# Broadcasting the mLSTM gate rows across partitions through DRAM instead of by selector matmuls

A Trainium2 kernel in Tile, reviewed for correctness before it was run.

## The reference

~~~python
import math
import jax, jax.numpy as jnp
from jax import lax
import numpy as np
D_MODEL = 4096
BATCH = 1
SEQ = 256
DEPTH = 1
MEM_LEN = 256
SWA_HEADS = 16
SWA_KV_HEADS = 4
SWA_HEAD_DIM = 128
WINDOW = 128
BLOCK = 128
M_HEADS = 4
M_QK_DIM = 128
M_V_DIM = 256
M_CHUNK = 128
CONV_WIDTH = 4
X_HEADS = 4
X_HEAD_DIM = 256
NUM_BUCKETS = 32
MAX_DISTANCE = 128
SWA_W = SWA_HEADS * SWA_HEAD_DIM
SWA_KV_W = SWA_KV_HEADS * SWA_HEAD_DIM
M_QK_W = M_HEADS * M_QK_DIM
M_V_W = M_HEADS * M_V_DIM
X_W = X_HEADS * X_HEAD_DIM
MIX_W = SWA_W + M_V_W + X_W
IN_SPLITS = (
    SWA_W, SWA_KV_W, SWA_KV_W, SWA_W,
    M_QK_W, M_QK_W, M_V_W, M_HEADS, M_HEADS, M_V_W, M_V_W,
    X_W, X_W,
)
IN_W = sum(IN_SPLITS)
DEEPNORM_ALPHA = (2.0 * DEPTH) ** 0.25
DEEPNORM_BETA = (8.0 * DEPTH) ** -0.25
LN_EPS = 1e-5
HEAD_NORM_EPS = 1e-6
kernel_name = "hymba_swa_mlstm_memxattn_deepnorm"
def _split_points(sizes):
    pts, acc = [], 0
    for s in sizes[:-1]:
        acc += s
        pts.append(acc)
    return pts
def layer_norm(x, g, b):
    xf = x.astype(jnp.float32)
    mu = jnp.mean(xf, axis=-1, keepdims=True)
    var = jnp.mean(jnp.square(xf - mu), axis=-1, keepdims=True)
    return (xf - mu) * lax.rsqrt(var + LN_EPS) * g.astype(jnp.float32) + b.astype(jnp.float32)
def t5_bucket(dist):
    max_exact = NUM_BUCKETS // 2
    is_small = dist < max_exact
    ratio = jnp.maximum(dist, max_exact).astype(jnp.float32) / max_exact
    large = max_exact + (jnp.log(ratio) / math.log(MAX_DISTANCE / max_exact)
                         * (NUM_BUCKETS - max_exact)).astype(jnp.int32)
    large = jnp.minimum(large, NUM_BUCKETS - 1)
    return jnp.where(is_small, dist, large)
def causal_depthwise_conv(x, w, b):
    c = x.shape[-1]
    y = lax.conv_general_dilated(
        x, w[:, None, :].astype(x.dtype), window_strides=(1,),
        padding=((CONV_WIDTH - 1, 0),),
        dimension_numbers=("NWC", "WIO", "NWC"),
        feature_group_count=c)
    return y + b.astype(x.dtype)
def swa_attention(q, k, v, rel_bias, sinks):
    B, S = q.shape[0], q.shape[1]
    nb = S // BLOCK
    G = SWA_HEADS // SWA_KV_HEADS
    q = q.reshape(B, nb, BLOCK, SWA_KV_HEADS, G, SWA_HEAD_DIM)
    k = k.reshape(B, nb, BLOCK, SWA_KV_HEADS, SWA_HEAD_DIM)
    v = v.reshape(B, nb, BLOCK, SWA_KV_HEADS, SWA_HEAD_DIM)
    shift = lambda t: jnp.concatenate([jnp.zeros_like(t[:, :1]), t[:, :-1]], axis=1)
    kk = jnp.concatenate([shift(k), k], axis=2)
    vv = jnp.concatenate([shift(v), v], axis=2)
    s = jnp.einsum("bnqkgd,bnskd->bnkgqs", q, kk).astype(jnp.float32) * (SWA_HEAD_DIM ** -0.5)
    qi = jnp.arange(BLOCK, dtype=jnp.int32)[:, None]
    si = jnp.arange(2 * BLOCK, dtype=jnp.int32)[None, :]
    dist = qi + BLOCK - si
    in_win = (dist >= 0) & (dist < WINDOW)
    first = (jnp.arange(nb) == 0)[:, None, None]
    valid = in_win[None] & ~(first & (si < BLOCK)[None])
    bucket = t5_bucket(jnp.clip(dist, 0, MAX_DISTANCE - 1))
    bias = rel_bias[bucket].astype(jnp.float32)
    bias = bias.transpose(2, 0, 1).reshape(SWA_KV_HEADS, G, BLOCK, 2 * BLOCK)
    s = jnp.where(valid[None, :, None, None], s + bias, -jnp.inf)
    sink = sinks.astype(jnp.float32).reshape(SWA_KV_HEADS, G)[None, None, :, :, None, None]
    m = jnp.maximum(jnp.max(s, axis=-1, keepdims=True), sink)
    p = jnp.exp(s - m)
    denom = jnp.sum(p, axis=-1, keepdims=True) + jnp.exp(sink - m)
    o = jnp.einsum("bnkgqs,bnskd->bnqkgd", (p / denom).astype(vv.dtype), vv)
    return o.reshape(B, S, SWA_W)
def mlstm_chunkwise(q, k, v, i_pre, f_pre):
    B, S = q.shape[0], q.shape[1]
    nc, L = S // M_CHUNK, M_CHUNK
    to_chunks = lambda t: jnp.moveaxis(
        t.astype(jnp.float32).reshape((B, nc, L) + t.shape[2:]), 3, 1)
    q = to_chunks(q)
    k = to_chunks(k) * (M_QK_DIM ** -0.5)
    v = to_chunks(v)
    log_i = to_chunks(i_pre)
    log_f = jax.nn.log_sigmoid(to_chunks(f_pre))
    b = jnp.cumsum(log_f, axis=-1)
    g = b[..., -1]
    a = g[..., None] - b + log_i
    m_loc = jnp.max(a, axis=-1)
    w = jnp.exp(a - m_loc[..., None])
    C_loc = jnp.einsum("bhclv,bhcld->bhcvd", w[..., None] * v, k)
    n_loc = jnp.einsum("bhcl,bhcld->bhcd", w, k)
    def step(carry, xs):
        C, n, m = carry
        g_c, m_l, C_l, n_l = xs
        m_new = jnp.maximum(g_c + m, m_l)
        sp = jnp.exp(g_c + m - m_new)
        sl = jnp.exp(m_l - m_new)
        C_new = sp[..., None, None] * C + sl[..., None, None] * C_l
        n_new = sp[..., None] * n + sl[..., None] * n_l
        return (C_new, n_new, m_new), (C, n, m)
    init = (jnp.zeros((B, M_HEADS, M_V_DIM, M_QK_DIM), jnp.float32),
            jnp.zeros((B, M_HEADS, M_QK_DIM), jnp.float32),
            jnp.zeros((B, M_HEADS), jnp.float32))
    xs = (jnp.moveaxis(g, 2, 0), jnp.moveaxis(m_loc, 2, 0),
          jnp.moveaxis(C_loc, 2, 0), jnp.moveaxis(n_loc, 2, 0))
    _, (C_prev, n_prev, m_prev) = lax.scan(step, init, xs)
    C_prev = jnp.moveaxis(C_prev, 0, 2)
    n_prev = jnp.moveaxis(n_prev, 0, 2)
    m_prev = jnp.moveaxis(m_prev, 0, 2)
    causal = jnp.tril(jnp.ones((L, L), dtype=bool))
    D = b[..., :, None] - b[..., None, :] + log_i[..., None, :]
    D = jnp.where(causal, D, -jnp.inf)
    inter = b + m_prev[..., None]
    m_t = jnp.maximum(inter, jnp.max(D, axis=-1))
    Sm = jnp.einsum("bhctd,bhcsd->bhcts", q, k) * jnp.exp(D - m_t[..., None])
    w_inter = jnp.exp(inter - m_t)
    num = (jnp.einsum("bhcts,bhcsv->bhctv", Sm, v)
           + w_inter[..., None] * jnp.einsum("bhctd,bhcvd->bhctv", q, C_prev))
    den = jnp.sum(Sm, axis=-1) + w_inter * jnp.einsum("bhctd,bhcd->bhct", q, n_prev)
    h = num / jnp.maximum(jnp.abs(den), jnp.exp(-m_t))[..., None]
    return jnp.moveaxis(h, 1, 3).reshape(B, S, M_HEADS, M_V_DIM)
def setup_inputs(seed: int = 0) -> dict:
    key = jax.random.key(seed)
    ks = jax.random.split(key, 14)
    f32 = jnp.float32
    x = jax.random.normal(ks[0], (BATCH, SEQ, D_MODEL), f32)
    mem = jax.random.normal(ks[1], (BATCH, MEM_LEN, D_MODEL), f32)
    w_in = jax.random.normal(ks[2], (D_MODEL, IN_W), f32) * D_MODEL ** -0.5
    conv_w = jax.random.normal(ks[3], (CONV_WIDTH, 2 * M_QK_W), f32) * CONV_WIDTH ** -0.5
    conv_b = 0.01 * jax.random.normal(ks[4], (2 * M_QK_W,), f32)
    b_i = 0.1 * jax.random.normal(ks[5], (M_HEADS,), f32)
    b_f = 3.0 + 3.0 * jax.random.uniform(ks[6], (M_HEADS,), f32)
    m_norm_g = 1.0 + 0.02 * jax.random.normal(ks[7], (M_V_W,), f32)
    rel_bias = 0.1 * jax.random.normal(ks[8], (NUM_BUCKETS, SWA_HEADS), f32)
    sinks = jax.random.normal(ks[9], (SWA_HEADS,), f32)
    w_mem_kv = jax.random.normal(ks[10], (D_MODEL, 2 * X_W), f32) * D_MODEL ** -0.5
    w_out = jax.random.normal(ks[11], (MIX_W, D_MODEL), f32) * (MIX_W ** -0.5) * DEEPNORM_BETA
    ln_g = 1.0 + 0.02 * jax.random.normal(ks[12], (D_MODEL,), f32)
    ln_b = 0.02 * jax.random.normal(ks[13], (D_MODEL,), f32)
    return {"x": x, "mem": mem, "w_in": w_in, "conv_w": conv_w, "conv_b": conv_b,
            "b_i": b_i, "b_f": b_f, "m_norm_g": m_norm_g, "rel_bias": rel_bias,
            "sinks": sinks, "w_mem_kv": w_mem_kv, "w_out": w_out,
            "ln_g": ln_g, "ln_b": ln_b}
def reference(x, mem, w_in, conv_w, conv_b, b_i, b_f, m_norm_g, rel_bias, sinks,
              w_mem_kv, w_out, ln_g, ln_b):
    B, S, _ = x.shape
    for _layer in range(DEPTH):
        proj = jnp.einsum("bsd,de->bse", x, w_in)
        (a_q, a_k, a_v, a_z, m_q, m_k, m_v, m_i, m_f, m_o, m_z, c_q, c_z) = jnp.split(
            proj, _split_points(IN_SPLITS), axis=-1)
        a_out = swa_attention(
            a_q.reshape(B, S, SWA_HEADS, SWA_HEAD_DIM),
            a_k.reshape(B, S, SWA_KV_HEADS, SWA_HEAD_DIM),
            a_v.reshape(B, S, SWA_KV_HEADS, SWA_HEAD_DIM),
            rel_bias, sinks)
        a_out = a_out.astype(jnp.float32) * jax.nn.silu(a_z.astype(jnp.float32))
        qk = jax.nn.silu(causal_depthwise_conv(jnp.concatenate([m_q, m_k], axis=-1), conv_w, conv_b))
        mq, mk = jnp.split(qk, [M_QK_W], axis=-1)
        i_pre = m_i.astype(jnp.float32) + b_i.astype(jnp.float32)
        f_pre = m_f.astype(jnp.float32) + b_f.astype(jnp.float32)
        h = mlstm_chunkwise(
            mq.reshape(B, S, M_HEADS, M_QK_DIM), mk.reshape(B, S, M_HEADS, M_QK_DIM),
            m_v.reshape(B, S, M_HEADS, M_V_DIM), i_pre, f_pre)
        h = jax.nn.sigmoid(m_o.astype(jnp.float32)).reshape(B, S, M_HEADS, M_V_DIM) * h
        mu = jnp.mean(h, axis=-1, keepdims=True)
        var = jnp.mean(jnp.square(h - mu), axis=-1, keepdims=True)
        h = (h - mu) * lax.rsqrt(var + HEAD_NORM_EPS) * m_norm_g.astype(jnp.float32).reshape(M_HEADS, M_V_DIM)
        m_out = h.reshape(B, S, M_V_W) * jax.nn.silu(m_z.astype(jnp.float32))
        mkv = jnp.einsum("bmd,de->bme", mem, w_mem_kv)
        mem_k, mem_v = jnp.split(mkv, [X_W], axis=-1)
        mem_k = mem_k.reshape(B, MEM_LEN, X_HEADS, X_HEAD_DIM)
        mem_v = mem_v.reshape(B, MEM_LEN, X_HEADS, X_HEAD_DIM)
        cs = jnp.einsum("bqhd,bmhd->bhqm", c_q.reshape(B, S, X_HEADS, X_HEAD_DIM),
                        mem_k).astype(jnp.float32) * (X_HEAD_DIM ** -0.5)
        cp = jax.nn.softmax(cs, axis=-1)
        c_out = jnp.einsum("bhqm,bmhd->bqhd", cp.astype(mem_v.dtype), mem_v).reshape(B, S, X_W)
        c_out = c_out.astype(jnp.float32) * jax.nn.silu(c_z.astype(jnp.float32))
        mix = jnp.concatenate([a_out, m_out, c_out], axis=-1).astype(x.dtype)
        y = jnp.einsum("bse,ed->bsd", mix, w_out)
        x = layer_norm(DEEPNORM_ALPHA * x.astype(jnp.float32) + y.astype(jnp.float32),
                       ln_g, ln_b).astype(x.dtype)
    return x
_first_inputs = setup_inputs
def setup_inputs(seed=0):
    import zlib
    import numpy as np
    out = dict(_first_inputs(seed))
    spreads = {}
    factors = {'mem': 3.723,
     'conv_b': 8.0,
     'b_i': 8.0,
     'm_norm_g': 8.0,
     'rel_bias': 8.0,
     'sinks': 8.0,
     'w_mem_kv': 3.749,
     'ln_g': 2.879,
     'ln_b': 2.879}
    for name, (base, spread) in spreads.items():
        noise = np.random.default_rng([zlib.crc32(name.encode()), seed]).standard_normal(out[name].shape)
        drawn = base * np.exp(spread * noise) if base else spread * noise
        out[name] = __import__('jax').numpy.asarray(drawn.astype(out[name].dtype))
    for name, factor in factors.items():
        out[name] = (out[name] * factor).astype(out[name].dtype)
    return out
_narrow_inputs = setup_inputs
def setup_inputs(seed=0):
    out = dict(_narrow_inputs(seed))
    wider = {'b_i': 12.0, 'm_norm_g': 6.54, 'rel_bias': 6.82, 'sinks': 5.89, 'ln_g': 3.24, 'ln_b': 3.24}
    for name, times in wider.items():
        mean = out[name].mean()
        out[name] = (mean + times * (out[name] - mean)).astype(out[name].dtype)
    return out
_drawn_inputs = setup_inputs
def setup_inputs(seed=0):
    import zlib
    import numpy as np
    out = dict(_drawn_inputs(seed))
    spreads = {}
    factors = {'b_i': 3.985}
    for name, (base, spread) in spreads.items():
        noise = np.random.default_rng([zlib.crc32(name.encode()), seed]).standard_normal(out[name].shape)
        drawn = base * np.exp(spread * noise) if base else spread * noise
        out[name] = __import__('jax').numpy.asarray(drawn.astype(out[name].dtype))
    for name, factor in factors.items():
        out[name] = (out[name] * factor).astype(out[name].dtype)
    return out
~~~

## The kernel before

This version passed the check below.

~~~python
import math
from collections import deque
from contextlib import ExitStack
from functools import partial
import concourse.bass as bass
import concourse.tile as tile
from concourse import mybir
from concourse._compat import with_exitstack
F32 = mybir.dt.float32
F32R = mybir.dt.float32r
AF = mybir.ActivationFunctionType
ALU = mybir.AluOpType
AX = mybir.AxisListType
P = 128
D = 4096
T = 256
KT = D // P
NEG = -1.0e30
ALPHA = 2.0 ** 0.25
LN_EPS = 1e-5
HEAD_NORM_EPS = 1e-6
LOOK = 2
HELD = 8
WARM = 4
QS = 128 ** -0.5
XS = 256 ** -0.5
A_Q, A_K, A_V, A_Z = 0, 2048, 2560, 3072
M_Q, M_K, M_V, M_I, M_F, M_O, M_Z = 5120, 5632, 6144, 7168, 7172, 7176, 8200
C_Q, C_Z = 9224, 10248
K_ORDER = list(range(16, 24)) + list(range(24, 32)) + list(range(0, 16))
@with_exitstack
def hybrid_layer(ctx, tc, t, out):
    nc = tc.nc
    PSUM = bass.MemoryType.PSUM
    const = ctx.enter_context(tc.tile_pool(name="const", bufs=1))
    unit = ctx.enter_context(tc.tile_pool(name="unit", bufs=34))
    raws = ctx.enter_context(tc.tile_pool(name="raws", bufs=4))
    his = ctx.enter_context(tc.tile_pool(name="his", bufs=3))
    los = ctx.enter_context(tc.tile_pool(name="los", bufs=3))
    half = ctx.enter_context(tc.tile_pool(name="half", bufs=6))
    quarter = ctx.enter_context(tc.tile_pool(name="quarter", bufs=6))
    small = ctx.enter_context(tc.tile_pool(name="small", bufs=2))
    dram = ctx.enter_context(tc.tile_pool(name="dram", bufs=1, space=bass.MemoryType.DRAM))
    acc = ctx.enter_context(tc.tile_pool(name="acc", bufs=4, space=PSUM))
    att = ctx.enter_context(tc.tile_pool(name="att", bufs=4, space=PSUM))
    def U(name, shape=(P, 4, 256), dt=F32):
        return unit.tile(list(shape), dt, name=name, tag="u")
    def H(name, shape=(P, 2, 256), dt=F32):
        return half.tile(list(shape), dt, name=name, tag="h")
    def Q(name, shape=(P, T), dt=F32):
        return quarter.tile(list(shape), dt, name=name, tag="q")
    def psum(name, shape, pool=None):
        pool = pool or att
        tl = pool.tile([P, 512], F32, name=name, tag="acc" if pool is acc else "att")
        n = 1
        for s in shape[1:]:
            n *= s
        v = tl[: shape[0], :n]
        if len(shape) == 3:
            v = v.rearrange("p (a b) -> p a b", a=shape[1])
        elif len(shape) == 4:
            v = v.rearrange("p (a b c) -> p a b c", a=shape[1], b=shape[2])
        return v
    wr, wc, wv = t["w_rows"], t["w_cols"], t["w_mv"]
    stream, ready, stages = deque(), deque(), deque()
    clock = [0, 0]
    posts = []
    def split(hi, lo, raw):
        nc.scalar.copy(hi, raw)
        nc.vector.tensor_tensor(lo, raw, hi.bitcast(F32), op=ALU.subtract)
    def raw_tile():
        return raws.tile([P, 1024], F32, name="raw", tag="raw")
    def act_tile(c):
        return U(f"act{c}", (P, 2, 2, 256), F32R)
    def load_act(src, dst, c):
        raw = raw_tile()
        nc.sync.dma_start(raw, src[:, c * 1024:(c + 1) * 1024])
        for u in range(2):
            a = act_tile(u)
            split(a[:, :, 0], a[:, :, 1],
                  raw[:, u * 512:(u + 1) * 512].rearrange("p (a b) -> p a b", a=2))
            dst.append(a)
    def w_tiles(pool):
        if pool == "unit":
            return [U(nm, (P, 1024), F32R) for nm in ("hiu", "lou")]
        return [his.tile([P, 1024], F32R, name="hi", tag="hi"),
                los.tile([P, 1024], F32R, name="lo", tag="lo")]
    def load_w(src, shape, pool=""):
        n = shape[0] * shape[1]
        hi, lo = w_tiles(pool)
        raw = raw_tile()
        nc.sync.dma_start(raw[:, :n], src)
        split(hi[:, :n], lo[:, :n], raw[:, :n])
        return [v[:, :n].rearrange("p (a b) -> p a b", a=shape[0]) for v in (hi, lo)]
    def load_first(act, dst, w):
        ra, rw = raw_tile(), raw_tile()
        hi, lo = w_tiles("")
        a = [act_tile(0), act_tile(1)]
        for k in range(4):
            r = ra[:, k * 256:(k + 1) * 256]
            nc.sync.dma_start(r, act[:, k * 256:(k + 1) * 256])
            split(a[k // 2][:, k % 2, 0], a[k // 2][:, k % 2, 1], r)
            if k < 2:
                s = slice(k * 512, (k + 1) * 512)
                nc.sync.dma_start(rw[:, s], w[:, s])
                split(hi[:, s], lo[:, s], rw[:, s])
        dst.extend(a)
        ready.append([v.rearrange("p (a b) -> p a b", a=2) for v in (hi, lo)])
    def fetch(look=LOOK):
        while stream and len(ready) <= look:
            item = stream.popleft()
            if item[0] == "act":
                load_act(*item[1:])
            elif item[0] == "first":
                load_first(*item[1:])
            else:
                ready.append(load_w(*item[1:]))
        return ready.popleft()
    def later(fn, gap=2):
        stages.append((fn, gap, clock[0]))
    def after(*fns):
        posts.extend((clock[0] + 1 + i, fn) for i, fn in enumerate(fns))
    def pump():
        clock[0] += 1
        due = [p for p in posts if p[0] <= clock[0]]
        posts[:] = [p for p in posts if p[0] > clock[0]]
        for _, fn in due:
            fn()
        while stages and clock[0] >= stages[0][1] + max(stages[0][2], clock[1]):
            clock[1] = clock[0]
            stages.popleft()[0]()
    def flush():
        while stages:
            stages.popleft()[0]()
    def act_of(act, k):
        a = act[k // 2]
        return a[:, k % 2, 0], a[:, k % 2, 1]
    def mm3(o, xhl, w, kk, tok, cols, first, last):
        xh, xl = xhl
        wh, wl = w[0][:, kk, cols], w[1][:, kk, cols]
        nc.tensor.matmul(o, xh[:, tok], wh, start=first, stop=False)
        nc.tensor.matmul(o, xh[:, tok], wl, start=False, stop=False)
        nc.tensor.matmul(o, xl[:, tok], wh, start=False, stop=last)
    tiles = [slice(0, P), slice(P, T)]
    def rows_tiles():
        return [acc.tile([P, 512], F32, name=f"rows{i}", tag="acc") for i in range(2)]
    def rows_block(get, ncol):
        ps = rows_tiles()
        for g in range(16):
            w = fetch()
            for kk in range(2):
                n = 2 * g + kk
                for i in range(2):
                    mm3(ps[i][:, :ncol], get(n), w, kk, tiles[i], slice(0, ncol), n == 0, n == KT - 1)
            pump()
        return ps
    def cols_block(act, out, *fns):
        ps = acc.tile([P, 2, T], F32, name="cols", tag="acc")
        for g in range(4):
            wh, wl = fetch()
            for kk in range(8):
                k = 8 * g + kk
                a = act[k // 2][:, k % 2]
                nc.tensor.matmul(ps, wh[:, kk], a, start=(k == 0), stop=False)
                nc.tensor.matmul(ps[:, 0], wl[:, kk], a[:, 0], start=False, stop=(k == KT - 1))
            pump()
        def total():
            low = Q("low")
            nc.scalar.copy(low, ps[:, 1])
            nc.vector.tensor_tensor(out(), ps[:, 0], low, op=ALU.add)
        after(total, *fns)
    mem, x = [], []
    mem_k, x_k = partial(act_of, mem), partial(act_of, x)
    def plan_rows(b, n=1):
        stream.extend(("w", wr[bb, g], (2, 512)) for bb in range(b, b + n) for g in range(16))
    def plan_cols(b, n):
        stream.extend(("w", wc[bb, g], (8, P)) for bb in range(b, b + n) for g in range(4))
    stream.append(("first", t["memT"], mem, wr[0, 0]))
    for g in range(1, 16):
        if g % 2 == 0:
            stream.append(("act", t["memT"], mem, g // 2))
        stream.append(("w", wr[0, g], (2, 512)))
    plan_rows(1)
    for j in range(8):
        for g in range(4):
            stream.append(("w", wc[j, g], (8, P)))
            if j < 5 and g == 0:
                stream.append(("act", t["xT"], x, j))
            if j == 7 and g > 0:
                stream.append(("act", t["xT"], x, 4 + g))
    plan_cols(8, 8)
    stream.extend(("w", wv[b, g], (2, 344)) for b in range(3) for g in range(16))
    plan_cols(16, 8)
    plan_rows(2, 4)
    plan_cols(24, 4)
    plan_rows(6)
    plan_cols(28, 40)
    plan_rows(7, 7)
    stream.extend(("w", wr[14, g], (2, 512), "unit" if g >= 11 else "") for g in range(16))
    idle = H("idle", (P, 256))
    nc.vector.memset(idle, 0.0)
    ips = psum("idle_ps", (P, 256))
    for _ in range(WARM):
        nc.tensor.matmul(ips, idle[:, :P], idle, start=True, stop=True)
    def cload(name, shape, *srcs):
        c = const.tile(list(shape), F32, name=name)
        for rows, src in srcs:
            later(partial(nc.sync.dma_start, c[rows], src), 1)
        return c
    every = slice(None)
    ident = cload("ident", (P, P), (every, t["ident"]))
    buck = cload("buck", (33, 384), (every, t["buckets"]))
    rb = cload("rb", (33, 16), (slice(0, 32), t["rel_bias"]), (slice(32, 33), t["neg"]))
    causal = cload("causal", (P, P), (every, t["causal"]))
    sel = cload("sel", (4, 4, P), (every, t["sel"]))
    sink = cload("sink", (P, 16), (every, t["sinks"].partition_broadcast(P)))
    convw = cload("convw", (P, 8, 4), (every, t["conv_w"]))
    convb = cload("convb", (P, 8), (every, t["conv_b"]))
    bi, bf = cload("bi", (4, 1), (every, t["b_i"])), cload("bf", (4, 1), (every, t["b_f"]))
    ones4 = const.tile([4, P], F32, name="ones4")
    nc.vector.memset(ones4, 1.0)
    bias_d = const.tile([16, 384], F32, name="bias_d")
    bias_dram = dram.tile([16, 384], F32, name="bias_dram")
    def bias_stage():
        ps = psum("bias_ps", (16, 384))
        nc.tensor.matmul(ps, rb, buck, start=True, stop=True)
        nc.scalar.copy(bias_d, ps)
    later(bias_stage, 4)
    later(partial(nc.sync.dma_start, bias_dram, bias_d), 4)
    memv = [[U(f"memv{i}{v}", (P, 1024), F32R) for v in "hl"] for i in range(2)]
    for b in range(2):
        ps = rows_block(mem_k, 512)
        after(*[partial(split, *[v[:, b * 512:(b + 1) * 512] for v in memv[i]], ps[i]) for i in range(2)])
    def load_bias(g):
        b = U(f"bias{g}")
        src = bass.AP(bias_dram.tensor, bias_dram.offset + 4 * g * 384, [[1, P], [384, 4], [1, 256]])
        nc.sync.dma_start(b, src)
        return b
    def bias_of(b, heads, n):
        v = b[:, heads, :n]
        (part, rows, _) = v.ap
        return bass.AP(v.tensor, v.offset + n - 1, [part, rows, [-1, n]])
    def pair(name, n=4, w=T):
        return [U(f"{name}{v}", (P, n, w), F32R) for v in "hl"]
    def product3(o, lhs, rhs, first=True, last=True):
        nc.tensor.matmul(o, lhs[0], rhs[0], start=first, stop=False)
        nc.tensor.matmul(o, lhs[0], rhs[1], start=False, stop=False)
        nc.tensor.matmul(o, lhs[1], rhs[0], start=False, stop=last)
    memk = [pair(f"memk{i}") for i in range(2)]
    def cols_split(act, dst, j):
        z = []
        def room():
            z.append(Q("z"))
            return z[0]
        cols_block(act, room, lambda: split(dst[0][:, j], dst[1][:, j], z[0]))
    for j in range(8):
        cols_split(mem, memk[j // 4], j % 4)
    cq = [pair(f"cq{i}") for i in range(2)]
    co = [U(f"co{i}") for i in range(2)]
    def cross_head(h):
        p, pT = H("c_p"), [H(f"c_pT{v}", dt=F32R) for v in "hl"]
        def scores():
            sc = psum("c_sc", (P, 2, 256))
            for i in range(2):
                for d in range(2):
                    j = 2 * h + d
                    product3(sc[:, i], [v[:, j % 4, i * P:(i + 1) * P] for v in cq[j // 4]],
                             [v[:, j % 4] for v in memk[j // 4]], d == 0, d == 1)
            nm = small.tile([P, 2], F32, name="c_nm")
            nc.vector.tensor_reduce(nm, sc, axis=AX.X, op=ALU.max, negate=True)
            nc.vector.tensor_scalar_mul(nm, nm, XS)
            ssum = small.tile([P, 2], F32, name="c_sum")
            for i in range(2):
                nc.scalar.activation(p[:, i], sc[:, i], AF.Exp, bias=nm[:, i:i + 1], scale=XS,
                                     accum_out=ssum[:, i:i + 1])
            rs = small.tile([P, 2], F32, name="c_rs")
            nc.vector.reciprocal(rs, ssum)
            for i in range(2):
                nc.vector.tensor_scalar_mul(p[:, i], p[:, i], rs[:, i:i + 1])
        def turn():
            tp = psum("c_tp", (P, 2, 2, P))
            for m in range(2):
                for i in range(2):
                    nc.tensor.transpose(tp[:, m, i], p[:, i, m * P:(m + 1) * P], ident)
            split(*[v.rearrange("p a b -> p (a b)") for v in pT], tp.rearrange("p a b c -> p (a b c)"))
        def values():
            o = psum("c_o", (P, 2, 256))
            for d in range(2):
                s = slice(h * 256 + d * P, h * 256 + (d + 1) * P)
                for m in range(2):
                    product3(o[:, d], [v[:, s] for v in memv[m]], [v[:, m] for v in pT], m == 0, m == 1)
            nc.vector.tensor_copy(co[h // 2][:, (h % 2) * 2:(h % 2) * 2 + 2], o)
        later(scores, 3)
        later(turn)
        later(values)
    for j in range(8):
        cols_split(x, cq[j // 4], j % 4)
        if j % 2:
            cross_head(j // 2)
    vext = [U(f"vext{i}", (P, 4, 257)) for i in range(2)]
    gate = [small.tile([P, 8], F32, name=f"gate{i}", bufs=1) for i in range(2)]
    for i in range(2):
        nc.gpsimd.memset(vext[i][:, :, 256:257], 1.0)
    def m_values(b, ps):
        lo, hi = b * 344, (b + 1) * 344
        for i in range(2):
            for h in range(4):
                s, e = max(lo, h * 256), min(hi, (h + 1) * 256)
                if s < e:
                    nc.scalar.copy(vext[i][:, h, s - h * 256:e - h * 256], ps[i][:, s - lo:e - lo])
            if b == 2:
                nc.vector.tensor_copy(gate[i], ps[i][:, 336:344])
    for b in range(3):
        after(partial(m_values, b, rows_block(x_k, 344)))
    g4_units = []
    def g4(name, n=T):
        if n == 1:
            return small.tile([4, 1], F32, name=name, bufs=1)
        k = len(g4_units)
        g4_units.append(U(f"g4_{k // 4}", (4, 4, T)) if k % 4 == 0 else g4_units[k - k % 4])
        return g4_units[k][:, k % 4, :n]
    ig, fg, cc, rr = g4("ig"), g4("fg"), g4("cc"), g4("rr")
    bc, cm, en, mt = g4("bc"), g4("cm"), g4("en"), g4("mt")
    af, ef, uf, lnu = g4("af"), g4("ef"), g4("uf"), g4("lnu")
    ru, logf, inter = g4("ru"), g4("logf"), g4("inter")
    ga, wst, win = small.tile([4, P], F32, name="ga", bufs=1), g4("wst", P), \
        small.tile([4, P], F32, name="win", bufs=1)
    mloc, mnew, nmnew = g4("mloc", 1), g4("mnew", 1), g4("nmnew", 1)
    gcol = small.tile([P, 5, 4], F32, name="gcol", bufs=1)
    dec = U("dec", (P, 4, 2, P))
    def gates_turn():
        gps = psum("g_ps", (4, 2, T))
        for i in range(2):
            for k in range(2):
                nc.tensor.matmul(gps[:, k, i * P:(i + 1) * P], gate[i][:, 4 * k:4 * k + 4], ident,
                                 start=True, stop=True)
        nc.vector.tensor_scalar_add(ig, gps[:, 0], bi)
        nc.vector.tensor_scalar_add(fg, gps[:, 1], bf)
        nc.vector.scalar_tensor_tensor(af, fg, -1.0, fg, op0=ALU.mult, op1=ALU.max)
    def gates_e():
        nc.scalar.activation(ef, af, AF.Exp, scale=-1.0)
    def gates_u():
        nc.vector.tensor_scalar_add(uf, ef, 1.0)
        nc.vector.reciprocal(ru, uf)
        nc.vector.scalar_tensor_tensor(af, uf, 1.0, ef, op0=ALU.subtract, op1=ALU.subtract)
        nc.vector.tensor_tensor(af, af, ru, op=ALU.mult)
    def gates_ln():
        nc.scalar.activation(lnu, uf, AF.Ln)
    def gates_log():
        nc.vector.tensor_tensor(lnu, lnu, af, op=ALU.subtract)
        nc.vector.scalar_tensor_tensor(logf, fg, 0.0, lnu, op0=ALU.min, op1=ALU.subtract)
        for c in range(2):
            s = slice(c * P, (c + 1) * P)
            nc.vector.tensor_tensor_scan(bc[:, s], ones4, logf[:, s], 0.0, op0=ALU.mult, op1=ALU.add)
        nc.vector.tensor_tensor(cc, ig, bc, op=ALU.subtract)
    def gates_max():
        for c in range(2):
            s = slice(c * P, (c + 1) * P)
            nc.vector.tensor_tensor_scan(cm[:, s], ones4, cc[:, s], -3.0e38, op0=ALU.mult, op1=ALU.max)
        nc.vector.tensor_scalar_add(ga, cc[:, :P], bc[:, P - 1:P])
        nc.vector.tensor_reduce(mloc, ga, axis=AX.X, op=ALU.max)
        nc.vector.tensor_tensor(mnew, mloc, bc[:, P - 1:P], op=ALU.max)
        nc.vector.tensor_scalar_mul(nmnew, mnew, -1.0)
    def gates_m():
        nc.vector.tensor_copy(inter[:, :P], bc[:, :P])
        nc.vector.tensor_scalar_add(inter[:, P:], bc[:, P:], mnew)
        nc.vector.tensor_tensor(mt, bc, cm, op=ALU.add)
        nc.vector.tensor_tensor(mt, mt, inter, op=ALU.max)
        nc.vector.tensor_tensor(rr, bc, mt, op=ALU.subtract)
        nc.vector.tensor_tensor(win, inter[:, P:], mt[:, P:], op=ALU.subtract)
    def gates_exp():
        nc.scalar.activation(wst, ga, AF.Exp, bias=nmnew)
        nc.scalar.activation(win, win, AF.Exp)
        nc.scalar.activation(en, mt, AF.Exp, scale=-1.0)
    def gates_cols():
        ps = psum("gcol", (P, 5, 4))
        for n, src in enumerate((cc[:, :P], cc[:, P:], en[:, :P], en[:, P:], wst)):
            nc.tensor.matmul(ps[:, n], src, ident[:4, :4], start=True, stop=True)
        nc.vector.tensor_copy(gcol, ps)
    def decay(hp):
        ps = psum("dec_ps", (P, 2, 256))
        for j in range(2):
            nc.tensor.matmul(ps[:, j], sel[:, 2 * hp + j], rr, start=True, stop=True)
        nc.vector.tensor_tensor(
            dec[:, 2 * hp:2 * hp + 2].rearrange("p a b c -> p (a b) c"),
            ps.rearrange("p a (b c) -> p (a b) c", b=2),
            causal.unsqueeze(1).to_broadcast([P, 4, P]), op=ALU.add)
    def decay_exp(hp):
        for h in (2 * hp, 2 * hp + 1):
            for c in range(2):
                nc.scalar.activation(dec[:, h, c], dec[:, h, c], AF.Exp, bias=gcol[:, c, h:h + 1])
    for fn in (gates_turn, gates_e, gates_u, gates_ln, gates_log, gates_max, gates_m, gates_exp, gates_cols):
        later(fn, 2 if fn is gates_turn else 1)
    for fn in (decay, decay_exp):
        for hp in range(2):
            later(partial(fn, hp), 1)
    mq, mk = U("mq"), U("mk")
    def conv_of(j):
        xp, y = [], []
        def room():
            xp.append(Q("xp", (P, 259)))
            nc.gpsimd.memset(xp[0][:, :3], 0.0)
            return xp[0][:, 3:]
        def taps():
            y.append(Q("conv"))
            nc.vector.tensor_scalar_mul(y[0], xp[0][:, 3:259], convw[:, j, 3:4])
            for i in range(3):
                nc.vector.scalar_tensor_tensor(y[0], xp[0][:, i:i + T], convw[:, j, i:i + 1], y[0],
                                               op0=ALU.mult, op1=ALU.add)
        def silu():
            if j < 4:
                nc.scalar.activation(mq[:, j], y[0], AF.Silu, bias=convb[:, j:j + 1])
            else:
                nc.scalar.activation(y[0], y[0], AF.Silu, bias=convb[:, j:j + 1])
                nc.vector.tensor_scalar_mul(mk[:, j - 4], y[0], QS)
        return room, taps, silu
    for j in range(8):
        cols_block(x, *conv_of(j))
    kt = H("kt", (P, 4, P))
    state = U("state", (P, 4, 257))
    qw = H("qw", (P, 4, P))
    def keys_turn():
        ps = psum("kt_ps", (P, 4, P))
        for h in range(4):
            nc.tensor.transpose(ps[:, h], mk[:, h, :P], ident)
        nc.scalar.copy(kt, ps)
    def state_of(h):
        wvx = Q("wvx", (P, 257))
        nc.vector.tensor_scalar_mul(wvx, vext[0][:, h], gcol[:, 4, h:h + 1])
        def product():
            ps = psum("st_ps", (P, 257))
            nc.tensor.matmul(ps, kt[:, h], wvx, start=True, stop=True)
            nc.scalar.copy(state[:, h], ps)
        return product
    def states(hp):
        fns = [state_of(2 * hp), state_of(2 * hp + 1)]
        stages.appendleft((lambda: [f() for f in fns], 1, clock[0]))
    def weigh_queries():
        ps = psum("wi_ps", (P, 4, P))
        for h in range(4):
            nc.tensor.matmul(ps[:, h], sel[:, h], win, start=True, stop=True)
        nc.vector.tensor_tensor(qw, ps, mq[:, :, P:], op=ALU.mult)
    def m_scores(hp):
        ps = psum("ms_ps", (P, 2, 2, P))
        for j in range(2):
            for c in range(2):
                s = slice(c * P, (c + 1) * P)
                nc.tensor.matmul(ps[:, j, c], mk[:, 2 * hp + j, s], mq[:, 2 * hp + j, s],
                                 start=True, stop=True)
        dv = dec[:, 2 * hp:2 * hp + 2].rearrange("p a b c -> p (a b c)")
        nc.vector.tensor_tensor(dv, ps.rearrange("p a b c -> p (a b c)"), dv, op=ALU.mult)
    later(keys_turn, 4)
    for hp in range(2):
        later(partial(states, hp), 1)
    later(weigh_queries)
    for hp in range(2):
        later(partial(m_scores, hp), 1)
    mo = [U(f"mo{i}") for i in range(2)]
    def m_out(b, i, ps):
        nc.scalar.activation(mo[i][:, 2 * b:2 * b + 2], ps[i].rearrange("p (a b) -> p a b", a=2), AF.Sigmoid)
    for b in range(2):
        ps = rows_block(x_k, 512)
        after(*[partial(m_out, b, i, ps) for i in range(2)])
    flush()
    mng = U("mng")
    nc.sync.dma_start(mng.rearrange("p a b -> p (a b)"), t["m_norm_g"].partition_broadcast(P))
    mvs = small.tile([P, 2, 2, 2, 2], F32, name="mvs", bufs=1)
    def m_head(i, h):
        ps = psum("mh_ps", (P, 257))
        nc.tensor.matmul(ps, dec[:, h, i], vext[i][:, h], start=True, stop=(i == 0))
        if i == 1:
            nc.tensor.matmul(ps, qw[:, h], state[:, h], start=False, stop=True)
        den = small.tile([P, 1], F32, name="den")
        nc.vector.tensor_scalar(den, ps[:, 256:257], -1.0, gcol[:, 2 + i, h:h + 1],
                                op0=ALU.mult, op1=ALU.max)
        nc.vector.tensor_tensor(den, ps[:, 256:257], den, op=ALU.max)
        nc.vector.reciprocal(den, den)
        nc.vector.scalar_tensor_tensor(mo[i][:, h], ps[:, :256], den, mo[i][:, h],
                                       op0=ALU.mult, op1=ALU.mult)
        st = small.tile([P, 6], F32, name="st")
        nc.vector.bn_stats(st, mo[i][:, h])
        nc.vector.bn_aggr(mvs[:, h // 2, h % 2, i], st)
    def m_norm(hp):
        rstd = rsqrt(nc, small, mvs[:, hp, :, :, 1], HEAD_NORM_EPS, (P, 2, 2))
        for h in (2 * hp, 2 * hp + 1):
            for i in range(2):
                nc.vector.tensor_scalar(mo[i][:, h], mo[i][:, h], mvs[:, hp, h % 2, i, 0:1],
                                        rstd[:, h % 2, i:i + 1], op0=ALU.subtract, op1=ALU.mult)
    mixh, mixl = [None] * 8, [None] * 8
    def mix_unit(c):
        mixh[c], mixl[c] = U(f"mixh{c}", dt=F32R), U(f"mixl{c}", dt=F32R)
    for hp in range(2):
        for h in (2 * hp, 2 * hp + 1):
            for i in range(2):
                later(partial(m_head, i, h), 2 if hp == 0 else 1)
        later(partial(m_norm, hp), 1)
    def m_mix(b, i, z):
        tp = psum("mt_ps", (P, 4, P))
        zf = z.rearrange("p a b -> p (a b)")
        for q in range(4):
            nc.tensor.transpose(tp[:, q], zf[:, q * P:(q + 1) * P], ident)
        hv = mixh[4 + b][:, :, i * P:(i + 1) * P]
        nc.scalar.copy(hv, tp)
        nc.vector.tensor_tensor(mixl[4 + b][:, :, i * P:(i + 1) * P], tp, hv.bitcast(F32),
                                op=ALU.subtract)
    def m_gate(b, ps, i):
        if i == 0:
            mix_unit(4 + b)
        z = H("mz")
        nc.scalar.activation(z, ps[i].rearrange("p (a b) -> p a b", a=2), AF.Silu)
        nc.vector.tensor_tensor(z, z, mng[:, 2 * b:2 * b + 2], op=ALU.mult)
        nc.vector.tensor_tensor(z, z, mo[i][:, 2 * b:2 * b + 2], op=ALU.mult)
        later(partial(m_mix, b, i, z))
    for b in range(2):
        ps = rows_block(x_k, 512)
        for i in range(2):
            later(partial(m_gate, b, ps, i), 1)
    ak = U("ak")
    for j in range(4):
        cols_block(x, partial(ak.__getitem__, (slice(None), j)))
    flush()
    av = pair("av", 2, 512)
    ps = rows_block(x_k, 512)
    after(*[partial(split, av[0][:, i], av[1][:, i], ps[i]) for i in range(2)])
    ao = [None] * 4
    def swa_group(g, aq, bias):
        t0, t1 = H("t0", (P, 4, P)), U("t1")
        pT = [U(f"a_pT{v}", (P, 2, 512), F32R) for v in "hl"]
        pT0 = [H(f"a_pT0{v}", (P, 512), F32R) for v in "hl"]
        nm, se, ssum = (small.tile([P, 2, 4], F32, name=n) for n in ("a_nm", "a_se", "a_sum"))
        def scores():
            ps = psum("a_s0", (P, 4, P))
            for h in range(4):
                nc.tensor.matmul(ps[:, h], aq[:, h, :P], ak[:, g, :P], start=True, stop=True)
            nc.vector.scalar_tensor_tensor(t0, ps, QS, bias_of(bias, slice(0, 4), P), op0=ALU.mult, op1=ALU.add)
            for hp in range(2):
                ps = psum("a_s1", (P, 2, 256))
                for j in range(2):
                    nc.tensor.matmul(ps[:, j], aq[:, 2 * hp + j, P:], ak[:, g], start=True, stop=True)
                nc.vector.scalar_tensor_tensor(t1[:, 2 * hp:2 * hp + 2], ps, QS,
                                               bias_of(bias, slice(2 * hp, 2 * hp + 2), 256), op0=ALU.mult, op1=ALU.add)
        def maxima():
            nc.vector.tensor_reduce(nm[:, 0], t0, axis=AX.X, op=ALU.max, negate=True)
            nc.vector.tensor_reduce(nm[:, 1], t1, axis=AX.X, op=ALU.max, negate=True)
            sk = sink[:, 4 * g:4 * g + 4].unsqueeze(1).to_broadcast([P, 2, 4])
            nc.vector.scalar_tensor_tensor(nm, sk, -1.0, nm, op0=ALU.mult, op1=ALU.min)
            nc.vector.tensor_tensor(se, nm, sk, op=ALU.add)
        def exps():
            nc.scalar.activation(se, se, AF.Exp)
            for h in range(4):
                nc.scalar.activation(t0[:, h], t0[:, h], AF.Exp, bias=nm[:, 0, h:h + 1],
                                     accum_out=ssum[:, 0, h:h + 1])
        def exps1():
            for h in range(4):
                nc.scalar.activation(t1[:, h], t1[:, h], AF.Exp, bias=nm[:, 1, h:h + 1],
                                     accum_out=ssum[:, 1, h:h + 1])
        def norm():
            nc.vector.tensor_tensor(ssum, ssum, se, op=ALU.add)
            nc.vector.reciprocal(ssum, ssum)
            for n, tt in enumerate((t0, t1)):
                for h in range(4):
                    nc.vector.tensor_scalar_mul(tt[:, h], tt[:, h], ssum[:, n, h:h + 1])
        def turn():
            for src, dst in ((t0, pT0), (t1[:, :, :P], [v[:, 0] for v in pT]),
                             (t1[:, :, P:], [v[:, 1] for v in pT])):
                tp = psum("a_tp", (P, 4, P))
                for h in range(4):
                    nc.tensor.transpose(tp[:, h], src[:, h], ident)
                split(*dst, tp.rearrange("p a b -> p (a b)"))
        def values():
            o = ao[g] = U(f"ao{g}")
            vs = [[v[:, kt_, g * P:(g + 1) * P] for v in av] for kt_ in range(2)]
            ps = psum("a_o", (P, 512))
            product3(ps, vs[0], pT0)
            nc.scalar.copy(o[:, :, :P], ps.rearrange("p (a b) -> p a b", a=4))
            ps = psum("a_o", (P, 512))
            for kt_ in range(2):
                product3(ps, vs[kt_], [v[:, kt_] for v in pT], kt_ == 0, kt_ == 1)
            nc.vector.tensor_copy(o[:, :, P:], ps.rearrange("p (a b) -> p a b", a=4))
        for fn, gap in ((scores, 2), (maxima, 1), (exps, 1), (exps1, 1), (norm, 1), (turn, 2),
                        (values, 2)):
            later(fn, gap)
    for g in range(4):
        bias = load_bias(g)
        aq = U("aq")
        for j in range(4):
            cols_block(x, partial(aq.__getitem__, (slice(None), j)))
        swa_group(g, aq, bias)
    def gated(o, c, q):
        y, z = [], []
        def room():
            y.append(Q("y"))
            return y[0]
        def silu():
            z.append(Q("z"))
            nc.scalar.activation(z[0], y[0], AF.Silu)
        def gate():
            nc.vector.tensor_tensor(z[0], z[0], o, op=ALU.mult)
            split(mixh[c][:, q], mixl[c][:, q], z[0])
        cols_block(x, room, silu, gate)
    for j in range(8):
        if j % 4 == 0:
            mix_unit(6 + j // 4)
        gated(co[j // 4][:, j % 4], 6 + j // 4, j % 4)
    flush()
    for j in range(16):
        if j % 4 == 0:
            mix_unit(j // 4)
        gated(ao[j // 4][:, j % 4], j // 4, j % 4)
    lng, lnb = [], []
    for c in range(4):
        for lst, nm_ in ((lng, "ln_g"), (lnb, "ln_b")):
            u = U(f"{nm_}{c}", (P, 1024))
            later(partial(nc.sync.dma_start, u, t[nm_][c * 1024:(c + 1) * 1024].partition_broadcast(P)), 2 if lng else 4)
            lst.append(u)
    def mix_k(n):
        k = K_ORDER[n]
        return mixh[k // 4][:, k % 4], mixl[k // 4][:, k % 4]
    gbs = [H(f"gb{b}", (97, 512), F32R) for b in range(6)]
    gbq = [[Q(f"gb{b}{q}", (97, 256), F32R) for q in range(2)] for b in (6, 7)]
    def gain_rows(b):
        for q in range(2):
            s = slice((b % 2) * 512 + q * 256, (b % 2) * 512 + (q + 1) * 256)
            d = gbs[b][:, q * 256:(q + 1) * 256] if b < 6 else gbq[b - 6][q]
            g, v = lng[b // 2][:, s], lnb[b // 2][:, s]
            nc.scalar.copy(d[:64], g[:64])
            nc.vector.tensor_tensor(d[32:64], g[32:64], d[32:64].bitcast(F32), op=ALU.subtract)
            nc.scalar.copy(d[64:97], v[64:97])
            nc.vector.tensor_tensor(d[96:97], v[96:97], d[96:97].bitcast(F32), op=ALU.subtract)
    cols97 = []
    for i in range(2):
        col = small.tile([P, 97], F32, name=f"col{i}", bufs=1)
        nc.gpsimd.memset(col, 0.0)
        nc.gpsimd.memset(col[:, 64:65], 1.0)
        nc.gpsimd.memset(col[:, 96:97], 1.0)
        cols97.append(col)
    res = []
    stats = [small.tile([P, 8 + i, 6], F32, name=f"stats{i}", bufs=1) for i in range(2)]
    def residual(b, ps, i):
        r = res[b][:, i]
        nc.vector.scalar_tensor_tensor(r, r, ALPHA, ps[i], op0=ALU.mult, op1=ALU.add)
        nc.vector.bn_stats(stats[i][:, b], r)
    def gain(b, ps, i, cols=slice(0, 512)):
        r = res[b][:, i, cols]
        g = lng[b // 2][:, (b % 2) * 512:(b % 2) * 512 + 512][:, cols]
        nc.vector.tensor_tensor(r, r, g, op=ALU.mult)
    def load_res(b):
        r = U(f"r{b}", (P, 2, 512))
        nc.sync.dma_start(r.rearrange("p a b -> p (a b)"), t["x_res"][b])
        res.append(r)
    def moments(i, fill=lambda: None):
        mv = small.tile([P, 2], F32, name="mvo")
        nc.vector.bn_aggr(mv, stats[i].rearrange("p a b -> p (a b)"))
        rstd = rsqrt(nc, small, mv[:, 1:2], LN_EPS, fill=fill)
        nb = small.tile([P, 1], F32, name="nb")
        nc.vector.scalar_tensor_tensor(nb, mv[:, 0:1], -1.0, rstd, op0=ALU.mult, op1=ALU.mult)
        nbh = small.tile([P, 1], F32R, name="nbh")
        nc.vector.tensor_copy(nbh, nb)
        col = cols97[i]
        nbf = nbh.bitcast(F32)
        nc.vector.tensor_copy(col[:, 0:33:32], nbf.to_broadcast([P, 2]))
        nc.vector.tensor_scalar(col[:, 1:34:32], nb.to_broadcast([P, 2]), nbf, None, op0=ALU.subtract)
        return rstd, col
    def row_of(col):
        ps = psum("row_ps", (97, P))
        nc.tensor.transpose(ps, col, ident)
        row = small.tile([97, P], F32R, name="row")
        nc.vector.tensor_copy(row, ps)
        return row
    def normed(b, i, rstd, row):
        ps = psum("ln_ps", (P, 512), acc)
        if b < 6:
            nc.tensor.matmul(ps, row, gbs[b], start=True, stop=True)
        else:
            for q in range(2):
                nc.tensor.matmul(ps[:, q * 256:(q + 1) * 256], row, gbq[b - 6][q], start=True, stop=True)
        r = res[b][:, i]
        nc.vector.scalar_tensor_tensor(r, r, rstd, ps, op0=ALU.mult, op1=ALU.add)
        store(b, i)
    def store(b, i):
        nc.sync.dma_start(out[i * P:(i + 1) * P, b * 512:(b + 1) * 512], res[b][:, i])
    for b in range(7):
        load_res(b)
        if b:
            later(partial(gain_rows, b - 1), 4)
        if b == 6:
            later(partial(gain_rows, 6), 4)
            later(partial(gain_rows, 7), 4)
        ps = rows_block(mix_k, 512)
        after(*[partial(fn, b, ps, i) for i in range(2) for fn in (residual, gain)])
    load_res(7)
    ps0 = acc.tile([P, 512], F32, name="last0", tag="acc")
    ps1 = [psum(f"last1{q}", (P, 256)) for q in range(2)]
    halves = [slice(0, 256), slice(256, 512)]
    held = []
    for g in range(16):
        w = fetch()
        for kk in range(2):
            n = 2 * g + kk
            mm3(ps0, mix_k(n), w, kk, tiles[0], slice(0, 512), n == 0, n == KT - 1)
            if g < 16 - HELD:
                for q in range(2):
                    mm3(ps1[q], mix_k(n), w, kk, tiles[1], halves[q], n == 0, False)
        if g >= 16 - HELD:
            held.append((g, w))
        pump()
    def residual1(q):
        r = res[7][:, 1, halves[q]]
        nc.vector.scalar_tensor_tensor(r, r, ALPHA, ps1[q], op0=ALU.mult, op1=ALU.add)
        nc.vector.bn_stats(stats[1][:, 7 + q], r)
    residual(7, [ps0], 0)
    rstd, col = moments(0)
    gain(7, None, 0)
    done = 0
    for q in range(2):
        for g, w in held:
            for kk in range(2):
                n = 2 * g + kk
                mm3(ps1[q], mix_k(n), w, kk, tiles[1], halves[q], False, n == KT - 1)
            if q:
                if done == 0:
                    row = row_of(col)
                    residual1(0)
                    gain(7, None, 1, halves[0])
                while done < 8 and done < 2 + 2 * (g - held[0][0]):
                    normed(done, 0, rstd, row)
                    done += 1
    residual1(1)
    rstd, col = moments(1, partial(gain, 7, None, 1, halves[1]))
    row = row_of(col)
    for b in range(8):
        normed(b, 1, rstd, row)
    in_order(tc)
def in_order(tc):
    last = {}
    edge = mybir.DependencyInfo(mybir.DependencyClass.NoSync, mybir.DependencyReason.DATA)
    for i in list(tc.nc.cur_bb.bb.instructions):
        if i.engine in last:
            tc.add_manual_dep(i, last[i.engine], edge, reason="order")
        last[i.engine] = i.name
def rsqrt(nc, pool, var, eps, shape=(P, 1), fill=lambda: None):
    v, y, w = (pool.tile(list(shape), F32, name=n) for n in ("rs_v", "rs_y", "rs_w"))
    nc.vector.tensor_scalar_add(v, var, eps)
    nc.scalar.activation(y, v, AF.Sqrt)
    fill()
    nc.vector.reciprocal(y, y)
    if shape == (P, 1):
        nc.vector.scalar_tensor_tensor(w, y, y, v, op0=ALU.mult, op1=ALU.mult)
    else:
        nc.vector.tensor_tensor(w, y, y, op=ALU.mult)
        nc.vector.tensor_tensor(w, w, v, op=ALU.mult)
    nc.vector.tensor_scalar(w, w, -0.5, 1.5, op0=ALU.mult, op1=ALU.add)
    nc.vector.tensor_tensor(y, y, w, op=ALU.mult)
    return y
def _buckets():
    import numpy as np
    one = np.zeros((33, 384), np.float32)
    for u in range(384):
        dist = u - 127
        if not 0 <= dist < 128:
            one[32, u] = 1.0
            continue
        if dist < 16:
            b = dist
        else:
            b = 16 + int(np.float32(math.log(dist / 16.0)) / np.float32(math.log(8.0)) * np.float32(16))
        one[min(b, 31), u] = 1.0
    return one
def _layout(a):
    import numpy as np
    a = {k: np.asarray(v) for k, v in a.items()}
    w_in, w_kv, w_out = a["w_in"], a["w_mem_kv"], a["w_out"]
    def rows(w, width):
        n = w.shape[1] // width
        return w.reshape(16, 2, P, n, width).transpose(3, 0, 2, 1, 4).reshape(n, 16, P, 2 * width)
    def cols(w):
        n = w.shape[1] // P
        return w.reshape(4, 8, P, n, P).transpose(3, 0, 2, 1, 4).reshape(n, 4, P, 1024)
    wo = w_out.reshape(KT, P, D)[K_ORDER].reshape(D, D)
    xm = a["x"][0]
    d = {}
    d["w_rows"] = np.concatenate([
        rows(w_kv[:, 1024:], 512), rows(w_in[:, M_O:M_O + 1024], 512), rows(w_in[:, M_Z:M_Z + 1024], 512),
        rows(w_in[:, A_V:A_V + 512], 512), rows(wo, 512)])
    d["w_cols"] = np.concatenate([
        cols(w_kv[:, :1024]), cols(w_in[:, C_Q:C_Q + 1024]), cols(w_in[:, M_Q:M_Q + 1024]),
        cols(w_in[:, A_K:A_K + 512]), cols(w_in[:, A_Q:A_Q + 2048]), cols(w_in[:, C_Z:C_Z + 1024]),
        cols(w_in[:, A_Z:A_Z + 2048])])
    d["w_mv"] = rows(w_in[:, M_V:M_V + 1032], 344)
    for name, v in (("xT", xm), ("memT", a["mem"][0])):
        d[name] = v.T.reshape(KT, P, T).transpose(1, 0, 2).reshape(P, KT * T)
    d["x_res"] = xm.reshape(2, P, 8, 512).transpose(2, 1, 0, 3).reshape(8, P, 1024)
    d["conv_w"] = a["conv_w"].reshape(4, 8, P).transpose(2, 1, 0)
    d["conv_b"] = a["conv_b"].reshape(8, P).T
    d["b_i"], d["b_f"] = a["b_i"].reshape(4, 1), a["b_f"].reshape(4, 1)
    for name in ("m_norm_g", "rel_bias", "sinks", "ln_g", "ln_b"):
        d[name] = a[name]
    d["ident"] = np.eye(P, dtype=np.float32)
    d["causal"] = np.where(np.arange(P)[:, None] > np.arange(P)[None, :], np.float32(NEG), np.float32(0))
    d["sel"] = np.repeat(np.eye(4, dtype=np.float32)[:, :, None], P, axis=2)
    d["buckets"] = _buckets()
    d["neg"] = np.full((1, 16), NEG, np.float32)
    return {k: np.ascontiguousarray(v) for k, v in d.items()}
def kernel(**inputs):
    import concourse.bacc as bacc
    from concourse.bass_utils import run_bass_kernel_spmd
    nc = bacc.Bacc("TRN2", target_bir_lowering=False, num_devices=1)
    arrays, aps = {}, {}
    for name, a in _layout(inputs).items():
        arrays[f"in_{name}"] = a
        aps[name] = nc.dram_tensor(f"in_{name}", a.shape, mybir.dt.from_np(a.dtype), kind="ExternalInput").ap()
    out = nc.dram_tensor("out_y", (T, D), F32, kind="ExternalOutput").ap()
    with tile.TileContext(nc) as tc:
        hybrid_layer(tc, aps, out)
    r = run_bass_kernel_spmd(nc, [arrays], core_ids=[0])
    return r.results[0]["out_y"].reshape(1, T, D)
~~~

## The change

The mLSTM part needs two four-row tables, the log-decay rows `rr` and the inter-chunk weights `win`, replicated on all 128 partitions. Earlier this was done with one-hot `sel` matmuls into PSUM. The new version writes both tables to small DRAM tiles and reads them back with `partition_broadcast(P)`, straight into `dec` and into a new tile `winb`. This takes fp32 matmuls and two PSUM uses off TensorE and drops the `sel` constant, with extra stage gaps to cover the round trip.

~~~diff
--- before.py
+++ after.py
@@ -211,9 +211,8 @@
     ident = cload("ident", (P, P), (every, t["ident"]))
     buck = cload("buck", (33, 384), (every, t["buckets"]))
     rb = cload("rb", (33, 16), (slice(0, 32), t["rel_bias"]), (slice(32, 33), t["neg"]))
     causal = cload("causal", (P, P), (every, t["causal"]))
-    sel = cload("sel", (4, 4, P), (every, t["sel"]))
     sink = cload("sink", (P, 16), (every, t["sinks"].partition_broadcast(P)))
     convw = cload("convw", (P, 8, 4), (every, t["conv_w"]))
     convb = cload("convb", (P, 8), (every, t["conv_b"]))
     bi, bf = cload("bi", (4, 1), (every, t["b_i"])), cload("bf", (4, 1), (every, t["b_f"]))
@@ -325,8 +324,11 @@
     ru, logf, inter = g4("ru"), g4("logf"), g4("inter")
     ga, wst, win = small.tile([4, P], F32, name="ga", bufs=1), g4("wst", P), \
         small.tile([4, P], F32, name="win", bufs=1)
     mloc, mnew, nmnew = g4("mloc", 1), g4("mnew", 1), g4("nmnew", 1)
+    rows_dram = dram.tile([4, T], F32, name="rows_dram")
+    win_dram = dram.tile([4, P], F32, name="win_dram")
+    winb = []
     gcol = small.tile([P, 5, 4], F32, name="gcol", bufs=1)
     dec = U("dec", (P, 4, 2, P))
     def gates_turn():
         gps = psum("g_ps", (4, 2, T))
@@ -376,25 +378,30 @@
         ps = psum("gcol", (P, 5, 4))
         for n, src in enumerate((cc[:, :P], cc[:, P:], en[:, :P], en[:, P:], wst)):
             nc.tensor.matmul(ps[:, n], src, ident[:4, :4], start=True, stop=True)
         nc.vector.tensor_copy(gcol, ps)
+    def spread_out():
+        nc.sync.dma_start(rows_dram, rr)
+        nc.sync.dma_start(win_dram, win)
+    def spread_in():
+        nc.sync.dma_start(dec.rearrange("p a b c -> p (a b c)"),
+                          rows_dram.rearrange("a b -> (a b)").partition_broadcast(P))
+        winb.append(H("winb", (P, 4, P)))
+        nc.sync.dma_start(winb[0].rearrange("p a b -> p (a b)"),
+                          win_dram.rearrange("a b -> (a b)").partition_broadcast(P))
     def decay(hp):
-        ps = psum("dec_ps", (P, 2, 256))
-        for j in range(2):
-            nc.tensor.matmul(ps[:, j], sel[:, 2 * hp + j], rr, start=True, stop=True)
-        nc.vector.tensor_tensor(
-            dec[:, 2 * hp:2 * hp + 2].rearrange("p a b c -> p (a b) c"),
-            ps.rearrange("p a (b c) -> p (a b) c", b=2),
-            causal.unsqueeze(1).to_broadcast([P, 4, P]), op=ALU.add)
+        dv = dec[:, 2 * hp:2 * hp + 2].rearrange("p a b c -> p (a b) c")
+        nc.vector.tensor_tensor(dv, dv, causal.unsqueeze(1).to_broadcast([P, 4, P]), op=ALU.add)
     def decay_exp(hp):
         for h in (2 * hp, 2 * hp + 1):
             for c in range(2):
                 nc.scalar.activation(dec[:, h, c], dec[:, h, c], AF.Exp, bias=gcol[:, c, h:h + 1])
-    for fn in (gates_turn, gates_e, gates_u, gates_ln, gates_log, gates_max, gates_m, gates_exp, gates_cols):
+    for fn in (gates_turn, gates_e, gates_u, gates_ln, gates_log, gates_max, gates_m, gates_exp, spread_out,
+               spread_in, gates_cols):
         later(fn, 2 if fn is gates_turn else 1)
     for fn in (decay, decay_exp):
         for hp in range(2):
-            later(partial(fn, hp), 1)
+            later(partial(fn, hp), 3 if fn is decay and hp == 0 else 1)
     mq, mk = U("mq"), U("mk")
     def conv_of(j):
         xp, y = [], []
         def room():
@@ -435,12 +442,9 @@
     def states(hp):
         fns = [state_of(2 * hp), state_of(2 * hp + 1)]
         stages.appendleft((lambda: [f() for f in fns], 1, clock[0]))
     def weigh_queries():
-        ps = psum("wi_ps", (P, 4, P))
-        for h in range(4):
-            nc.tensor.matmul(ps[:, h], sel[:, h], win, start=True, stop=True)
-        nc.vector.tensor_tensor(qw, ps, mq[:, :, P:], op=ALU.mult)
+        nc.vector.tensor_tensor(qw, winb[0], mq[:, :, P:], op=ALU.mult)
     def m_scores(hp):
         ps = psum("ms_ps", (P, 2, 2, P))
         for j in range(2):
             for c in range(2):
@@ -796,9 +800,8 @@
     for name in ("m_norm_g", "rel_bias", "sinks", "ln_g", "ln_b"):
         d[name] = a[name]
     d["ident"] = np.eye(P, dtype=np.float32)
     d["causal"] = np.where(np.arange(P)[:, None] > np.arange(P)[None, :], np.float32(NEG), np.float32(0))
-    d["sel"] = np.repeat(np.eye(4, dtype=np.float32)[:, :, None], P, axis=2)
     d["buckets"] = _buckets()
     d["neg"] = np.full((1, 16), NEG, np.float32)
     return {k: np.ascontiguousarray(v) for k, v in d.items()}
 def kernel(**inputs):
~~~

## The check

The check is the build for the chip, then a run in the instruction-level simulator with its race detector on. The run must end, and the outputs must be finite and agree with the reference within bounds. The ways it can end:

A. it passes
B. a data race: two accesses to the same memory (SBUF, PSUM or DRAM) that nothing orders, a PSUM bank conflict among them
C. a semaphore race: a wait that different increments can meet, or an increment or clear that is not ordered with a wait and can change what the wait sees
D. deadlock or hang: instructions wait on each other for ever, whether the build finds the cycle, the simulator stops, or the run times out
E. NaN or inf turns up in an output or on the way
F. wrong values: finite, but they differ from the reference by more than the check allows
G. a read of memory that was never written or still holds another tile's data, or an access out of bounds
H. the build refuses the kernel: no space, an operand or instruction that the hardware rules do not allow, or a check of the builder such as low-precision accumulation
I. the chip stops the program with an error

## The review, before the run

**DRAM round trip (most suspect).** `spread_out` writes `rows_dram` and `win_dram`. `spread_in` reads both back one pump later on the same SP queue. The Trainium skill's DMA page says queue order alone does not make written bytes visible to a later DMA, so a semaphore wait is required. Both buffers are tiles of the `dram` pool, so the write and the read are accesses to one tracked tile, and the framework emits the wait for that read-after-write. The read views keep the same tensor: `rows_dram.rearrange("a b -> (a b)").partition_broadcast(P)`. `bias_dram` already makes the same trip through a hand-built AP in the passing version. Its write and read are much further apart, so it is weaker evidence for this short distance. Each DRAM tile is written once, so no WAR or WAW arises.

**Producers.** `rr` is written in `gates_m`. `win` gets its difference there and its exponential in `gates_exp`. The stage list puts `spread_out` after `gates_exp`, so the exponentiated `win` is stored. All 256 columns of `rr` and all 128 of `win` are written, and nothing overwrites them later.

**Layout.** `rows_dram` flattens to h·256 + c·128 + t. `dec` is `(P, 4, 2, P)` with the same flattening, 1024 floats per partition. The old matmul put `rr[2*hp+j]` into block `j`, so the contents are identical. `winb` flattens to h·128 + t, matching `mq[:, :, P:]` in `weigh_queries`. Shapes and dtypes agree, and a 1-D `partition_broadcast` is already used for `sinks` and `ln_g`.

**Stage timing.** One stage runs per pump at most. With C0 the clock when the gates are queued:
- `gates_turn` runs at C0+2 and `gates_exp` at +9.
- `spread_out` runs at +10, `spread_in` at +11 and `gates_cols` at +12.
- `decay` runs at +15 and +16, `decay_exp` at +17 and +18.

The conv blocks supply 32 pumps, and `keys_turn` is queued only at +32. So `gcol` is written before `decay_exp` and `state_of` read it. `winb[0]` exists before `weigh_queries`, which sits behind it in the FIFO. The gap of 3 affects only speed.

**Half pool, 6 slots.** The cross heads hold three tiles each. Head 3 finishes about 7 pumps into the 48 pumps of the `m_values` blocks. At `spread_in` only `winb` is live, then `kt`, then `qw`: three at most. `winb` is 2 KB per partition, the slot size.

**Unit pool, 34 slots.** `dec` is now first written at +11 instead of at `decay`. Live units then are `x` 16, `co` 2, `vext` 2, gate units 4, `mq` 1 and `dec` 1, which is 26. `mk`, `state`, `mo` and `mng` bring it to 31. The earlier first write cannot starve the pool.

**SP order and hang.** `in_order` pins the SP stream, so the `spread_out` DMAs hold back later weight loads until `gates_exp` finishes. The ACT and DVE work they wait for needs only weight loads issued earlier on SP. Every wait points backwards in program order, so there is no cycle, only a possible TensorE bubble.

**In-place add.** `decay` reads and writes `dv` with the same AP, adding `causal`. All operands start at partition 0, and it waits for the broadcast DMA as a normal dependency.

**PSUM.** `dec_ps` and `wi_ps` are gone. The `att` tag loses users, and neither `att` nor `acc` gains any.

**Removed constant.** `sel` was used only in `decay` and `weigh_queries`, and both uses are gone along with the host array. The later constant loads shift one pump earlier, which is harmless.

**Descriptors and space.** The broadcasts are 128 runs of 4 KB and 2 KB, far below any limit. SBUF shrinks by the `sel` tile.

**Numerics.** A copy is at least as exact as a one-hot fp32 product. Masked entries still get -1e30 and exponentiate to 0.

The place that deserves the least trust is the short DRAM write-then-read between `spread_out` and `spread_in`.

A 0.91, B 0.03, C 0.01, D 0.02, E 0.005, F 0.01, G 0.005, H 0.01, I 0.00

Forecast: A

## The result

The version passed the check. It also gave the right result on a Trainium2 chip.

## Why

The evidence is a clean pass with the race detector on, plus a right result on a chip. No earlier try and no run with a part left out is shown, so the reasons below come from reading the code.

**Write then read through DRAM.** `spread_out` issues `nc.sync.dma_start(rows_dram, rr)` and the same for `win`. `spread_in` reads both back one stage later. A shared queue would not be enough: the Trainium skill's page "DMA: Bandwidth & Descriptors" says the data of an earlier DMA is only safe to read once its completion semaphore has its full count.

Here `rows_dram` and `win_dram` come from the `dram` pool. The read views `rows_dram.rearrange("a b -> (a b)")` and `win_dram.rearrange("a b -> (a b)")` still name those tiles. Tracked accesses to one tile get a read-after-write wait, and the detector reported no race. Whether a DRAM buffer outside the tile pools would get the same wait is not shown here.

**What is stored.** `gates_m` writes `rr` and puts a difference into `win`. `gates_exp` then turns `win` into its exponential in place. The tuple places `spread_out` after `gates_exp`, so the copy holds the final values. With `spread_out` one entry earlier, `win` would have been copied as a logarithm. Every access would still be ordered and the values finite but wrong (not run).

**Layout.** Flat `rows_dram` index is h·256 + c·128 + t. `dec` has shape `(P, 4, 2, P)` and flattens the same way. `win_dram` gives h·128 + t, which is what `winb` and `mq[:, :, P:]` use. Each partition receives the same row, as the one-hot `sel` product gave. `decay` then adds `causal` in place, after the broadcast DMA that filled `dv`.

**Stage order.** With C0 the clock when the gates are queued, `gates_exp` runs at C0+9, `spread_out` at +10, `spread_in` at +11, `gates_cols` at +12. `decay` runs at +15 and +16, and `decay_exp` at +17 and +18. `gcol` is therefore written before `decay_exp` reads it as a bias.

`winb[0]` exists from +11. `weigh_queries` is queued only after the 32 pumps of the conv blocks, behind everything above. The gap of 3 before `decay` carries no correctness: it only gives the DMAs time, and the tile dependency holds if they are late.

**Slots.** `dec` is first written at +11. In the old list `gates_cols` ran at +10 and the first `decay` at +11, so the first write sits at the same pump and between the same neighbours: `mq` at +7 and `mk` at +23. From C0 up to `mng`, with no release counted, the unit pool takes 31 of 34.

In the half pool, the tiles of the cross heads are done before C0. `winb`, `kt` and `qw` take three of six slots.

**No cycle on the SP queue.** `in_order` fixes the order of each engine's instructions. On SP, the weight loads needed by the work up to `gates_exp` come first in the code, then `spread_out`, then later loads. `spread_out` is the waiter and `gates_exp` on ScalarE is the holder. `gates_exp` stands earlier in the code and needs nothing that SP issues after `spread_out`. Later loads can be delayed, but nothing waits forward.

**Not settled.** The result does not show the emitted waits, whether outputs are bit-identical to the matmul version, or whether the change is faster.

## On a chip

A simulator pass leaves open whether the chip's DMA write to DRAM has really landed when the broadcast reads it; the skill's DMA page says that only the full completion count guarantees this, and the kernel leaves that wait to the framework. For this version a right result is reported on a Trainium2 chip, which agrees with the data having landed in that run but does not prove the order. That is one reported result, and nothing shown measures timing.

## The review in hindsight

The forecast was right. The deciding step was to name the short DRAM round trip as the main risk and close it by noting that write and read are "accesses to one tracked tile". The review also granted that `bias_dram` "is weaker evidence for this short distance". Checking that `spread_out` follows `gates_exp` closed another place where a quiet error could have hidden.

One step is inaccurate, without effect on the answer. The review says `dec` is "now first written at +11 instead of at `decay`" and calls this "the earlier first write". By the old tuple, `gates_cols` ran at +10 and the first `decay` at +11. The first write therefore stays at the same pump, and the slot order of the unit pool does not change at all. Counting the old list as well as the new one would have closed that point more simply.

## What to carry to other kernels

When a broadcast moves from a matmul to a trip through DRAM, check that write and read go through one tracked tile, because sharing a DMA queue does not order the data. Check next that the store comes after the last in-place update of its source, and that the flattened index of the DRAM tile equals that of the destination. When the first write of a pooled tile moves, count its place in both the old and the new schedule before judging slot pressure.
